# Recurrent and attention mixing layer with top-two expert routing

A Trainium2 kernel in raw Bass, and a series of changes to it. Each change is traced through the code, then its result is given.

The kernel runs in stages: `project_and_mix` writes `mixT`, `project_out` projects it and routes tokens, `plan_blocks` lays out expert blocks, `run_experts` computes them, and `combine` forms the output. Each stage gives every engine that it uses its own instruction queue, and hand-placed semaphores (`Signal` and `Chain`) order the queues. `project_out` walks 32 tiles of 128 tokens through two buffers, while SP loads, ScalarE and VectorE split fp32 operands into hi and lo parts, PE multiplies, and Pool folds squares and scatters token lists. `run_experts` loops over at most 24 iterations of four blocks, with two weight buffers chosen by the parity of the expert run. Dynamic counts such as `n_iter` are read from the plan table.

## The inputs

The reference program's inputs, by name, type and shape:

~~~text
x: float32 [1, 4096, 1024]
norm1_g: float32 [1, 1024]
w_in: float32 [1, 1024, 1792]
conv_w: float32 [1, 4, 512]
conv_b: float32 [1, 512]
w_rg: float32 [1, 8, 64, 64]
b_rg: float32 [1, 512]
w_ig: float32 [1, 8, 64, 64]
b_ig: float32 [1, 512]
lru_lambda: float32 [1, 512]
attn_sinks: float32 [1, 8]
rnn_out_g: float32 [1, 512]
attn_out_g: float32 [1, 512]
w_out: float32 [1, 1024, 1024]
norm2_g: float32 [1, 1024]
w_group_router: float32 [1, 1024, 4]
w_expert_router: float32 [1, 1024, 32]
w_gate: float32 [1, 32, 1024, 256]
w_up: float32 [1, 32, 1024, 256]
w_down: float32 [1, 32, 256, 1024]
final_g: float32 [1024]
~~~

## The kernel

This version passes the check below. Parts that the changes do not touch are left out, as marked.

~~~python
from contextlib import ExitStack
import numpy as np
import concourse.bass as bass
from concourse import mybir
ALU = mybir.AluOpType
ACT = mybir.ActivationFunctionType
AX = mybir.AxisListType
F32 = mybir.dt.float32
F32R = mybir.dt.float32r
BF16 = mybir.dt.bfloat16
I32 = mybir.dt.int32
U32 = mybir.dt.uint32
P = 128
D = 1024
KD = D // P
T = 4096
EPS = 1e-6
D_RNN = 512
RC = D_RNN // P
CONV = 4
LRU_C = 8.0
CHUNK = 64
HEADS, KV, HD = 8, 2, 64
G = HEADS // KV
D_ATTN = HEADS * HD
D_IN = 2 * D_RNN + D_ATTN + 2 * KV * HD
Q0, K0, V0 = 2 * D_RNN, 2 * D_RNN + D_ATTN, 2 * D_RNN + D_ATTN + KV * HD
GROUPS, EPG = 4, 8
E = GROUPS * EPG
TOP = 2
F = 256
FC = F // P
NEG = -1e30
TOK = 256
NG = T // TOK
TJ = TOK // P
NT = T // P
LIST = T + P
NB = T * TOP // P + E - 1
U_SHIFT = 2
U_BLK = 1 << U_SHIFT
NBLK = -(-NB // U_BLK) * U_BLK
GELU_K, GELU_C = (2 / np.pi) ** 0.5, 0.044715
class Signal:
    def __init__(self, ctx, nc, name, per, base=0, step=1):
        self.sem, self.per, self.base, self.step = ctx.enter_context(nc.semaphore(name)), per, base, step
    def wait(self, eng, g, n):
        value = (g * self.per + (self.base + n)) * self.step
        if not isinstance(value, int) or value > 0:
            eng.wait_ge(self.sem, value)
    def by(self, ins):
        ins.then_inc(self.sem, self.step)
class Chain:
    def __init__(self, ctx, nc, name, per=0):
        self.sem, self.per, self.before, self.n, self.g = ctx.enter_context(nc.semaphore(name)), per, 0, 0, None
    def step(self, ins):
        ins.then_inc(self.sem, 1)
        self.n += 1
# ... lines 59 to 62 left out
    def wait(self, eng):
        if self.g is None:
            eng.wait_ge(self.sem, self.before + self.n)
        else:
            eng.wait_ge(self.sem, self.g * self.per + (self.before + self.n))
# ... lines 68 to 71 left out
def project_and_mix(nc, x, norm1_g, w_in, conv_w, conv_b, w_rg, b_rg, w_ig, b_ig, lru_lambda, attn_sinks, mixT):
    with ExitStack() as ctx:
        def sb(name, shape, dt=F32):
            return ctx.enter_context(nc.sbuf_tensor(name, shape, dt))
        def ps(name, shape):
            return ctx.enter_context(nc.psum_tensor(name, shape, F32))
# ... lines 78 to 114 left out
        NCH = D_IN // P
        FIRST, REST = slice(Q0, D_IN), slice(0, Q0)
# ... lines 117 to 126 left out
        NQ = K0 - Q0
# ... lines 128 to 155 left out
        NCONST, CONST_STEPS = 5 + CONV + 4, 9
# ... lines 157 to 202 left out
        def _(pool):
            pool.memset(wg[:], 0.0).then_inc(gate_w_zero.sem, 1)
            pool.memset(ident[:], 0.0).then_inc(const_ready.sem, 1)
            pool.wait_ge(const_ready.sem, 1)
            pool.affine_select(out=ident[:], in_=ident[:], compare_op=ALU.not_equal, fill=1.0, base=0,
                               pattern=[[-1, P]], channel_multiplier=1).then_inc(const_ready.sem, 1)
            pool.memset(eps[:], EPS).then_inc(const_ready.sem, 1)
            for half in range(2):
                pool.wait_ge(const_ready.sem, 3 + half)
                pool.iota(pT[64 * half:64 * half + 64, 0, :].bitcast(I32), pattern=[[-1, P]], base=CHUNK,
                          channel_multiplier=1).then_inc(const_ready.sem, 1)
            pool.wait_ge(const_ready.sem, 5)
            for t in (xr, kT, vT, carry):
                pool.memset(t[:], 0.0).then_inc(const_ready.sem, 1)
            for dst, src in ((cb, conv_b), (brg, b_rg), (big, b_ig), (lam, lru_lambda)):
                pool.dma_start(dst[:], src[0].rearrange("(c p) -> p c", p=P),
                            allow_slow_non_contiguous=True).then_inc(consts_in.sem, 16)
            pool.dma_start(sink[:], attn_sinks[0].partition_broadcast(P)).then_inc(consts_in.sem, 16)
            for k in range(CONV):
                pool.dma_start(cw[:, k, :], conv_w[0, k].rearrange("(c p) -> p c", p=P),
                            allow_slow_non_contiguous=True).then_inc(consts_in.sem, 16)
            pool.wait_ge(gate_w_zero.sem, 1)
            for s, w in enumerate((w_rg, w_ig)):
                for half in range(2):
                    pool.dma_start(wg[64 * half:64 * half + 64, :, s, 64 * half:64 * half + 64],
                                w[0].rearrange("(c h) i o -> h i c o", h=2)[half]).then_inc(consts_in.sem, 16)
        @block.tensor
        def _(pe):
# ... lines 231 to 268 left out
            def gate(g, c):
# ... lines 270 to 273 left out
                gated.by(ins)
            pe.wait_ge(const_ready.sem, CONST_STEPS)
            for j in range(TJ):
                transpose_u(-1, j)
# ... lines 278 to 316 left out
        def _(a):
# ... lines 318 to 327 left out
            def split_hi(n, b, k, dst, src):
                return a.activation(dst(w_hi, k), src(b), ACT.Copy, scale=g1[:, bass.ds(k, 1)])
            a.wait_ge(const_ready.sem, CONST_STEPS)
            for j in range(TJ):
                square_x(-1, j)
# ... lines 333 to 432 left out
        def _(v):
            def chained(ins):
                step.step(ins)
                step.wait(v)
# ... lines 437 to 467 left out
            TERMS = 9
# ... lines 469 to 476 left out
            chained(v.tensor_scalar(neg_sink[:], sink[:], -1.0, None, ALU.mult))
            v.wait_ge(const_ready.sem, CONST_STEPS)
            chained(v.tensor_copy(pT[:, 1], pT[:, 0].bitcast(I32)))
            chained(v.tensor_scalar(pT[:, 2], pT[:, 1], -1.0, None, ALU.mult))
# ... lines 481 to 562 left out
def project_out(nc, x, mixT, rnn_out_g, attn_out_g, w_out, norm2_g, w_group_router, w_expert_router,
                h_rows, u_rows, lists, slots, seen_out):
    with ExitStack() as ctx:
        def sb(name, shape, dt=F32):
            return ctx.enter_context(nc.sbuf_tensor(name, shape, dt))
        def ps(name, shape):
            return ctx.enter_context(nc.psum_tensor(name, shape, F32))
# ... lines 570 to 572 left out
        R = GROUPS + E
# ... lines 574 to 606 left out
        LOGIT, RANK = 0, 64
# ... lines 608 to 626 left out
        ROUTE_STEPS, RANK_STEPS, NORM_STEPS = 14, 6, 2
        step = Chain(ctx, nc, "dve_step2", 2 * (ROUTE_STEPS + RANK_STEPS + NORM_STEPS))
        NCONST, CONST_STEPS = 3, 13
# ... lines 630 to 633 left out
        def _(sp):
            def load(i, b):
                mix_t = mix_cols[:, :, bass.ds(i * P, P)]
                sp.dma_start(mt[:, b], mix_t).then_inc(mix_in[b].sem, 16)
                sp.dma_start(xt[:, b], x_tiles[i]).then_inc(mix_in[b].sem, 16)
            pieces = [[(og[:, 0:RC], rnn_out_g[0].rearrange("(c p) -> p c", p=P))], []]
# ... lines 640 to 644 left out
            for v in range(KV):
                pieces[1].append((wst[64 * v:64 * v + 64, RC:],
                                  w_out[0, D_RNN:].rearrange("(v c d) n -> v d c n", v=KV, c=G)[v]))
            load(0, 0)
            for s in range(2):
                for dst, src in pieces[s]:
                    sp.dma_start(dst, src, allow_slow_non_contiguous=True).then_inc(w_half_in[s].sem, 16)
            load(1, 1)
            sp.dma_start(g2[:], norm2_g[0].partition_broadcast(P)).then_inc(consts_in.sem, 16)
            sp.dma_start(wr[:, :, 0:GROUPS], w_group_router[0].rearrange("(k p) e -> p k e", p=P),
                         allow_slow_non_contiguous=True).then_inc(consts_in.sem, 16)
            sp.dma_start(wr[:, :, GROUPS:], w_expert_router[0].rearrange("(k p) e -> p k e", p=P),
                         allow_slow_non_contiguous=True).then_inc(consts_in.sem, 16)
            sp.wait_ge(const_ready.sem, CONST_STEPS)
            sp.dma_start(lists.rearrange("(p n) one -> p (n one)", p=P), zeros[:]).then_inc(lists_zero.sem, 16)
            def tile(g, b):
                m_lo_done.wait(sp, g, b + 1)
# ... lines 662 to 664 left out
                if isinstance(g, int):
                    load((2 * g + b + 2) % NT, b)
                else:
                    load(sp.snap((g * 2 + (b + 2)) % NT), b)
                b_added.wait(sp, g, b + 1)
                sp.sem_inc(sp_begun.sem, 1)
# ... lines 671 to 676 left out
            with sp.Fori(1, NT // 2) as g:
                for b in range(2):
                    tile(g, b)
            sp.wait_ge(lists_zero.sem, 16)
            for b in range(2):
                sp.wait_ge(h_stored[b].sem, 16 * (NT // 2))
# ... lines 683 to 685 left out
        def _(pool):
            made = 0
            def then(ins):
                nonlocal made
                made += 1
                ins.then_inc(const_ready.sem, 1)
                pool.wait_ge(const_ready.sem, made)
# ... lines 693 to 702 left out
            then(pool.memset(lg[:], NEG))
            then(pool.memset(seen[:], 0.0))
            then(pool.memset(hsq[:], 0.0))
            then(pool.iota(iota_i[:], pattern=[[1, E]], base=0, channel_multiplier=0))
            then(pool.iota(tok0[:], pattern=[[P, 2]], base=0, channel_multiplier=1))
            assert made == CONST_STEPS
            pool.sem_inc(at_free.sem, 2)
            def fold(g, b):
                m_squared.wait(pool, g, b + 1)
                half_folded.by(pool.tensor_tensor(half_sum[:], sq[:, :, 0:RC // 2], sq[:, :, RC // 2:], ALU.add))
                half_folded.wait(pool, g, b + 1)
                summed.wait(pool, g, b)
                folded.by(pool.tensor_tensor(sq_sum[:], half_sum[:, :, 0], half_sum[:, :, 1], ALU.add))
# ... lines 716 to 725 left out
            fold(0, 0)
            def tile(g, b):
                t = 2 * g + b if isinstance(g, int) else 2
                fold(g, b + 1)
                if t >= 2:
                    scatter_done(g, b - 2)
                if t == 1:
                    pool.wait_ge(lists_zero.sem, 16)
                if t >= 1:
                    scatter(g, b - 1)
            for b in range(2):
                tile(0, b)
            with pool.Fori(1, NT // 2) as g:
                for b in range(2):
# ... lines 740 to 744 left out
        def _(pe):
            def product(dst, half, b, c0):
                for c in range(RC):
                    k = c0 + c
                    cut = bass.ts(half, N2)
                    ins = product3(pe, dst[:, half], m_hi[:, b, k], m_lo[:, b, k],
                                   o_hi[:, k, cut], o_lo[:, k, cut], c == 0, c == RC - 1)
                return ins
            def sum_squares(g, b):
                folded.wait(pe, g, b + 1)
                roots.wait(pe, g, b)
                for s in range(2):
                    ins = pe.matmul(sums[:, 2 * s:2 * s + 2], sq_sum[:, s], ones[:], start=True, stop=True)
                summed.by(ins)
# ... lines 759 to 768 left out
            def route(g, b):
                uT_done.wait(pe, g, b + 1)
                slots_done.wait(pe, g, b)
                for k in range(KD):
                    ins = pe.matmul(rt[:, LOGIT:LOGIT + R], uT[:, k], wr[:, k], start=(k == 0), stop=(k == KD - 1))
                routed.by(ins)
            pe.wait_ge(const_ready.sem, CONST_STEPS)
            sum_squares(0, 0)
            pe.wait_ge(o_lo_done.sem, RC)
            m_lo_done.wait(pe, 0, 1)
# ... lines 779 to 782 left out
            def tile(g, b):
                first = isinstance(g, int) and b == 0
                b_added.wait(pe, g, b)
                product(pb, 0, b, RC)
                if not first:
                    route(g, b - 1)
                b_done.by(product(pb, 1, b, RC))
                sum_squares(g, b + 1)
                m_lo_done.wait(pe, g, b + 2)
                a_added.wait(pe, g, b + 1)
                product(pa, 0, 1 - b, 0)
                a_done.by(product(pa, 1, 1 - b, 0))
                if not first:
                    rank(g, b - 1)
# ... lines 797 to 802 left out
            route(NT // 2 - 1, 1)
            rank(NT // 2 - 1, 1)
        @block.scalar
        def _(a):
            def split(g, b):
                mix_in[b % 2].wait(a, g, 1 + b // 2)
                folded.wait(a, g, b)
                m_squared.by(a.activation(sq[:].rearrange("p s c n -> p (s c) n"), mt[:, b % 2], ACT.Square))
                m_hi_done.by(a.activation(m_hi[:, b % 2], mt[:, b % 2], ACT.Copy))
            def root(g, b):
                summed.wait(a, g, b + 1)
                b_added.wait(a, g, b - 1)
                roots.by(a.activation(rab[:, b % 2], sums[:, 0:4:2], ACT.Sqrt, bias=epsc[:, 0:1], scale=1.0 / D_RNN))
            split(0, 0)
            for k in range(KD):
                if k % RC == 0:
                    a.wait_ge(w_half_in[k // RC].sem, 16 * (5, 4)[k // RC])
                o_hi_done.by(a.activation(o_hi[:, k], wst[:, k], ACT.Copy, scale=og[:, k:k + 1]))
                if k == RC - 1:
                    a.wait_ge(const_ready.sem, CONST_STEPS)
                    root(0, 0)
            def exps(g, b):
                group_max.wait(a, g, b + 1)
                group_exp.by(a.activation(pg[:], lg[:, 0:GROUPS], ACT.Exp, bias=ngm[:, 0:1], accum_out=gsum[:, 0:1]))
                expert_max.wait(a, g, b + 1)
                expert_exp.by(a.activation(ex[:], e8[:, 1:2], ACT.Exp, bias=nl[:, 0:1]))
            def tile(g, b):
                first = isinstance(g, int) and b == 0
                b_done.wait(a, g, b)
                split(g, b + 1)
                root(g, b + 1)
                b_added.wait(a, g, b + 1)
                u_ready.wait(a, g, b)
                h_squared.by(a.activation(hsq[:], ht[:, b], ACT.Square, accum_out=rh[:, 0:1]))
                h_squared.wait(a, g, b + 1)
                h_root.by(a.activation(rh[:, 1:2], rh[:, 0:1], ACT.Sqrt, bias=epsc[:, 0:1], scale=1.0 / D))
                if not first:
                    exps(g, b - 1)
                u_turned.wait(a, g, b + 1)
                uT_done.by(a.activation(uT[:], tps[:], ACT.Copy))
            for b in range(2):
                tile(0, b)
            with a.Fori(1, NT // 2) as g:
                for b in range(2):
                    tile(g, b)
            exps(NT // 2 - 1, 1)
        @block.vector
        def _(v):
            def chained(ins):
                step.step(ins)
                step.wait(v)
            def lower(g, b):
                m_hi_done.wait(v, g, b + 1)
                m_lo_done.by(v.tensor_tensor(m_lo[:, b % 2], mt[:, b % 2], m_hi[:, b % 2].bitcast(F32),
                                             ALU.subtract))
# ... lines 858 to 862 left out
            def choose(g, b):
# ... lines 864 to 884 left out
                step.step(v.tensor_scalar(hot[:, 0], iota_e[:], slot[:, 0:1], None, ALU.is_equal))
                chained(v.tensor_scalar(hot[:, 1], iota_e[:], slot[:, 1:2], None, ALU.is_equal))
                chosen_done.by(v.tensor_tensor(chosen[:], hot[:, 0], hot[:, 1], ALU.add))
            def place(g, b):
# ... lines 889 to 900 left out
                chained(v.tensor_copy(slots[:, bass.ds(g * 2 + b, 1)].rearrange("p one n -> p (one n)"), slot[:])
                        if not isinstance(g, int) else v.tensor_copy(slots[:, 2 * g + b], slot[:]))
                chained(v.tensor_copy(toki[par][:], tokf[:, par:par + 1]))
                step.step(v.tensor_scalar(tokf[:, par:par + 1], tokf[:, par:par + 1], 2.0 * P, None, ALU.add))
                slots_done.by(v.scalar_tensor_tensor(out=at[par][:], in0=slot[:, 0:2], scalar=float(LIST),
                                                     in1=slot[:, 2:4], op0=ALU.mult, op1=ALU.add))
            lower(0, 0)
            for k in range(KD):
                o_hi_done.wait(v, 0, k + 1)
                o_lo_done.by(v.scalar_tensor_tensor(out=o_lo[:, k], in0=wst[:, k], scalar=og[:, k:k + 1],
                                                    in1=o_hi[:, k].bitcast(F32), op0=ALU.mult, op1=ALU.subtract))
            v.wait_ge(const_ready.sem, CONST_STEPS)
            chained(v.tensor_copy(iota_e[:], iota_i[:]))
            chained(v.tensor_copy(tokf[:], tok0[:]))
            roots.wait(v, 0, 1)
            chained(v.reciprocal(rab[:, 0], rab[:, 0]))
            add_a(0, 0)
            v.wait_ge(consts_in.sem, 16 * NCONST)
            def tile(g, b):
                first = isinstance(g, int) and b == 0
                lower(g, b + 1)
                if not first:
                    choose(g, b - 1)
                b_done.wait(v, g, b + 1)
                a_added.wait(v, g, b + 1)
# ... lines 926 to 946 left out
            step.g, step.before, step.n = None, step.before + (NT // 2 - 1) * step.per, 0
            choose(NT // 2 - 1, 1)
            place(NT // 2 - 1, 1)
            step.wait(v)
            ranks_end.by(v.tensor_copy(seen_out[:], seen[:]))
EXPERT, NEXT, SPLIT, ROW, RUN, AFTER, LOAD, ITERS = range(8)
def plan_blocks(nc, seen, slots, plan_dram, plan, dest):
    with ExitStack() as ctx:
        def sb(name, shape, dt=F32):
            return ctx.enter_context(nc.sbuf_tensor(name, shape, dt))
        ones = sb("ones_p", [P, P], BF16)
        zero = sb("zero_p", [P, E])
        cnt_i, nb_i = sb("cnt_i", [P, E], I32), sb("nb_i", [P, E], I32)
        nb, end, start = sb("nb", [P, E]), sb("end", [P, E]), sb("start", [P, E])
        ie, io = sb("ie", [P, E], I32), sb("io", [P, E])
        ib, block_no = sb("ib", [P, 1], I32), sb("block_no", [P, 1])
        ends, past, hot, tmp = (sb(n, [P, E]) for n in ("ends", "past", "hot_p", "tmp"))
        col = sb("col", [P, 8])
        f = sb("f", [P, 12])
        iters = sb("iters", [P, 1], I32)
# ... lines 967 to 969 left out
        count = ctx.enter_context(nc.psum_tensor("count", [P, E], F32))
        const_ready, counted, planned = (Signal(ctx, nc, n, 0) for n in ("const_ready3", "counted", "planned"))
        out, back = Signal(ctx, nc, "plan_out", 0), Signal(ctx, nc, "plan_back", 0)
        step = Chain(ctx, nc, "dve_step3")
        block = ctx.enter_context(nc.Block())
        @block.gpsimd
        def _(pool):
            made = 0
            for make in (lambda: pool.memset(ones[:], 1.0), lambda: pool.memset(zero[:], 0.0),
                         lambda: pool.iota(ie[:], pattern=[[1, E]], base=0, channel_multiplier=0),
                         lambda: pool.iota(ib[:], pattern=[[1, 1]], base=0, channel_multiplier=1),
                         lambda: pool.memset(col[:], 0.0)):
                make().then_inc(const_ready.sem, 1)
                made += 1
                pool.wait_ge(const_ready.sem, made)
        @block.tensor
        def _(pe):
            pe.wait_ge(const_ready.sem, 5)
            pe.matmul(count[:], ones[:], seen[:], start=True, stop=True).then_inc(counted.sem, 1)
        @block.vector
        def _(v):
            def chained(ins):
                step.step(ins)
                step.wait(v)
# ... lines 994 to 1006 left out
            chained(v.tensor_scalar(col[:, EXPERT:EXPERT + 1], f[:, 0:1], float(E - 1), None, ALU.min))
            chained(v.tensor_scalar(hot[:], io[:], col[:, EXPERT:EXPERT + 1], None, ALU.is_equal))
            chained(v.tensor_tensor(tmp[:], hot[:], start[:], ALU.mult))
            total(f[:, 1:2], tmp[:])
# ... lines 1011 to 1013 left out
            total(f[:, 3:4], past[:])
            chained(v.tensor_scalar(col[:, NEXT:NEXT + 1], f[:, 3:4], float(E - 1), None, ALU.min))
            chained(v.tensor_scalar(hot[:], io[:], f[:, 3:4], None, ALU.is_equal))
            chained(v.tensor_tensor(tmp[:], hot[:], end[:], ALU.mult))
            total(f[:, 8:9], tmp[:])
            chained(v.tensor_scalar(past[:], end[:], f[:, 8:9], None, ALU.is_le))
            total(f[:, 9:10], past[:])
            chained(v.tensor_scalar(col[:, AFTER:AFTER + 1], f[:, 9:10], float(E - 1), None, ALU.min))
            chained(v.tensor_tensor(f[:, 4:5], block_no[:], f[:, 1:2], ALU.is_equal))
            chained(v.tensor_tensor(f[:, 5:6], block_no[:], end[:, E - 1:E], ALU.is_lt))
            chained(v.tensor_tensor(f[:, 4:5], f[:, 4:5], f[:, 5:6], ALU.mult))
            chained(v.tensor_scalar(f[:, 5:6], f[:, 3:4], float(E), None, ALU.is_lt))
            chained(v.tensor_tensor(col[:, SPLIT:SPLIT + 1], f[:, 4:5], f[:, 5:6], ALU.mult))
            chained(v.tensor_scalar(f[:, 5:6], f[:, 9:10], float(E), None, ALU.is_lt))
            chained(v.tensor_tensor(col[:, LOAD:LOAD + 1], col[:, SPLIT:SPLIT + 1], f[:, 5:6], ALU.mult))
            chained(v.tensor_tensor(f[:, 6:7], block_no[:], f[:, 1:2], ALU.subtract))
            chained(v.tensor_scalar(f[:, 6:7], f[:, 6:7], float(T // P), float(P), ALU.min, ALU.mult))
            chained(v.scalar_tensor_tensor(out=col[:, ROW:ROW + 1], in0=col[:, EXPERT:EXPERT + 1], scalar=float(LIST), in1=f[:, 6:7],
                                           op0=ALU.mult, op1=ALU.add))
            chained(v.tensor_scalar(tmp[:], nb[:], 0.0, None, ALU.is_gt))
            total(f[:, 6:7], tmp[:])
            chained(v.tensor_scalar(f[:, 6:7], f[:, 6:7], -1.0, None, ALU.add))
            chained(v.tensor_tensor(tmp[:], tmp[:], ends[:], ALU.mult))
            total(f[:, 7:8], tmp[:])
            chained(v.tensor_tensor(col[:, RUN:RUN + 1], f[:, 7:8], f[:, 6:7], ALU.min))
            chained(v.tensor_scalar(iters[:], end[:, E - 1:E], float(U_BLK - 1), None, ALU.add))
            chained(v.tensor_scalar(iters[:], iters[:], U_SHIFT, None, ALU.arith_shift_right))
            chained(v.tensor_copy(col[:, ITERS:ITERS + 1], iters[:]))
            planned.by(v.tensor_copy(tab[:], col[:]))
            sl = slots[:].rearrange("p t (s k) -> p t s k", k=TOP)
            chained(v.tensor_copy(row[:].rearrange("p (t k) -> p t k", k=TOP), sl[:, :, 0]))
            chained(v.tensor_tensor(big[:], row[:].unsqueeze(2).to_broadcast([P, NT * TOP, E]),
                                    io[:].unsqueeze(1).to_broadcast([P, NT * TOP, E]), ALU.is_equal))
            chained(v.tensor_tensor(big[:], big[:], start[:].unsqueeze(1).to_broadcast([P, NT * TOP, E]), ALU.mult))
            chained(v.tensor_reduce(row[:], big[:], AX.X, ALU.add))
# ... lines 1049 to 1051 left out
        def _(sp):
            sp.wait_ge(planned.sem, 1)
            sp.dma_start(plan_dram, tab[:]).then_inc(out.sem, 16)
            sp.wait_ge(out.sem, 16)
            sp.dma_start(plan[0:1, :], plan_dram.rearrange("(a b) c -> a (b c)", a=1)).then_inc(back.sem, 16)
            sp.wait_ge(back.sem, 16)
def run_experts(nc, plan, lists, u_rows, w_gate, w_up, w_down, y_rows):
    with ExitStack() as ctx:
        def sb(name, shape, dt=F32):
            return ctx.enter_context(nc.sbuf_tensor(name, shape, dt))
        def ps(name, shape):
            return ctx.enter_context(nc.psum_tensor(name, shape, F32))
        U = U_BLK
        NI = NBLK // U
# ... lines 1066 to 1082 left out
        GU_PARTS, DN_PARTS = 4, FC
        KS = KD // GU_PARTS
# ... lines 1085 to 1102 left out
        wd_rows = w_down[0].rearrange("e (c p) n -> e p c n", p=P)
        def planned(eng, blk, c, top, low=0):
            at = bass.ds(blk, 1) if not isinstance(blk, int) else slice(blk, blk + 1)
            return eng.value_load(plan_rows[:, at, c], min_val=low, max_val=top)
        def iterations(eng):
            return planned(eng, 0, ITERS, NI, T * TOP // P // U)
        def part(w, buf, k, n):
            return w[:, bass.ds(buf, 1), k:k + n].rearrange("p one k n -> p (one k) n")
        def row(w, buf, k, cut):
            return w[:, bass.ds(buf, 1), k, cut].rearrange("p one n -> p (one n)")
        @block.sync
        def _(sp):
            def load_index(blk, b):
                start = planned(sp, blk, ROW, E * LIST - P)
                idx_in[b].by(sp.dma_start(idx[b][:], lists[bass.ds(start, P), :]))
            def load_weights(e):
                for dst, src in ((gu_raw[:, :, 0:F], wg_rows), (gu_raw[:, :, F:], wu_rows), (dn_raw[:], wd_rows)):
                    sp.dma_start(dst, src[e]).then_inc(raw_in.sem, 16)
            for b in range(2):
                load_index(b, b)
            load_weights(planned(sp, 0, EXPERT, E - 1))
            for b in range(2, U):
                load_index(b, b)
            second = planned(sp, 0, NEXT, E - 1)
            sp.wait_ge(gu_lo_done.sem, GU_PARTS)
            sp.wait_ge(dn_lo_done.sem, DN_PARTS)
            sp.sem_inc(begun.sem, 1)
            load_weights(second)
            for b in range(U):
                sp.sem_inc(y_stored[b].sem, 16)
            sp.wait_ge(const_ready.sem, 3)
            n_iter = iterations(sp)
            with sp.Fori(0, NI) as g:
                with sp.If(g < n_iter):
                    for b in range(U):
                        gathered[b].wait(sp, g, 0)
                        sp.sem_inc(begun.sem, 1)
                        load_index(g * U + (b + U), b)
                        for n in range(2):
                            y_taken[n].wait(sp, g, b + 1)
                        sp.sem_inc(begun.sem, 1)
                        y_stored[b].by(sp.dma_start(y_blocks[g * U + b], ys[:, b]))
                        load = planned(sp, g * U + b, LOAD, 1)
                        with sp.If(load):
                            run, after = planned(sp, g * U + b, RUN, E - 1), planned(sp, g * U + b, AFTER, E - 1)
                            sp.wait_ge(gu_lo_done.sem, run * GU_PARTS + 2 * GU_PARTS)
                            sp.wait_ge(dn_lo_done.sem, run * DN_PARTS + 2 * DN_PARTS)
                            sp.sem_inc(begun.sem, 1)
                            load_weights(after)
                with sp.If(g + n_iter < NI):
                    unused = sp.snap((g + n_iter) % NI)
                    for b in range(U):
                        sp.dma_start(y_blocks[unused * U + b], no_rows[:]).then_inc(filled.sem, 16)
                with sp.Else():
                    sp.sem_inc(filled.sem, 16 * U)
            sp.wait_ge(filled.sem, 16 * U * NI)
            for b in range(U):
                sp.wait_ge(y_stored[b].sem, n_iter * 16 + 16)
                sp.wait_ge(idx_in[b].sem, n_iter * 16 + 16)
                sp.sem_inc(begun.sem, 1)
        @block.gpsimd
        def _(pool):
            pool.memset(idn[:], 0.0).then_inc(const_ready.sem, 1)
            pool.wait_ge(const_ready.sem, 1)
            pool.affine_select(out=idn[:], in_=idn[:], compare_op=ALU.not_equal, fill=1.0, base=0,
                               pattern=[[-1, P]], channel_multiplier=1).then_inc(const_ready.sem, 1)
            pool.wait_ge(const_ready.sem, 2)
            pool.memset(no_rows[:], 0.0).then_inc(const_ready.sem, 1)
            def gather(b):
                pool.sem_inc(begun.sem, 1)
                gathered[b].by(pool.indirect_dma_start(xg[b][:], None, u_rows,
                                                       bass.IndirectOffsetOnAxis(ap=idx[b][:, 0:1], axis=0)))
            def split_dn_lo(run, buf):
                for c in range(DN_PARTS):
                    pool.wait_ge(dn_hi_done.sem, run * DN_PARTS + (c + 1))
                    pool.tensor_tensor(part(dn_lo, buf, c, 1), dn_raw[:, c:c + 1],
                                       part(dn_hi, buf, c, 1).bitcast(F32), ALU.subtract
                                       ).then_inc(dn_lo_done.sem, 1)
            for b in range(U):
                idx_in[b].wait(pool, -1, 1)
                gather(b)
            split_dn_lo(0, 0)
            n_iter = iterations(pool)
            with pool.Fori(0, NI) as g:
                with pool.If(g < n_iter):
                    for b in range(U):
                        idx_in[b].wait(pool, g, 1)
                        turned.wait(pool, g, b - 1)
                        gather(b)
                        split = planned(pool, g * U + b, SPLIT, 1)
                        with pool.If(split):
                            run = planned(pool, g * U + b, RUN, E - 1)
                            split_dn_lo(run + 1, pool.snap((run + 1) % 2, min_val=0, max_val=1))
            for b in range(U):
                pool.wait_ge(gathered[b].sem, n_iter * 16 + 16)
                pool.sem_inc(begun.sem, 1)
        @block.tensor
        def _(pe):
            def turn(g, b):
# ... lines 1202 to 1204 left out
                turned.by(ins)
            def gate_up(b, buf, k0):
                for k in range(k0, k0 + KD // 2):
                    ins = product3(pe, gu[b % 2][:], x_hi[:, b % 2, k], x_lo[:, b % 2, k],
                                   row(gu_hi, buf, k, slice(0, 2 * F)), row(gu_lo, buf, k, slice(0, 2 * F)),
                                   k == 0, k == KD - 1)
                return ins
# ... lines 1212 to 1219 left out
            with pe.Fori(0, NI) as g:
                with pe.If(g < n_iter):
                    for b in range(U):
# ... lines 1223 to 1235 left out
                        gated.by(gate_up(b + 1, nbuf, KD // 2))
                        pe.wait_ge(dn_lo_done.sem, run * DN_PARTS + DN_PARTS)
                        h_lo_done.wait(pe, g, b + 1)
                        for n in range(2):
                            y_taken[n].wait(pe, g, b)
                            cut = slice(n * (D // 2), (n + 1) * (D // 2))
                            for c in range(FC):
                                ins = product3(pe, yp[n][:], h_hi[:, c], h_lo[:, c], row(dn_hi, buf, c, cut),
                                               row(dn_lo, buf, c, cut), c == 0, c == FC - 1)
                            down_done.by(ins)
                        run, buf = nrun, nbuf
        @block.scalar
        def _(a):
            def take_x(b):
                x_hi_done.by(a.activation(x_hi[:, b % 2], tps[:], ACT.Copy))
            def split_gu_hi(buf):
                for n in range(GU_PARTS):
                    a.activation(part(gu_hi, buf, n * KS, KS), gu_raw[:, n * KS:(n + 1) * KS], ACT.Copy
                                 ).then_inc(gu_hi_done.sem, 1)
            def split_dn_hi(buf):
                for c in range(DN_PARTS):
                    a.activation(part(dn_hi, buf, c, 1), dn_raw[:, c:c + 1], ACT.Copy).then_inc(dn_hi_done.sem, 1)
            for b in range(2):
                a.wait_ge(turned.sem, b + 1)
                take_x(b)
            a.wait_ge(raw_in.sem, 48)
            split_gu_hi(0)
            split_dn_hi(0)
            a.sem_inc(y_taken[0].sem, 1)
            n_iter = iterations(a)
            with a.Fori(0, NI) as g:
                with a.If(g < n_iter):
                    for b in range(U):
                        split = planned(a, g * U + b, SPLIT, 1)
                        gated.wait(a, g, b)
                        silu_done.by(a.activation(act_g[:], gu[b % 2][:, 0:F], ACT.Silu))
                        h_turned.wait(a, g, b + 1)
                        h_hi_done.by(a.activation(h_hi[:], hp[:], ACT.Copy))
                        turned.wait(a, g, b + 1)
                        take_x(b)
                        with a.If(split):
                            run = planned(a, g * U + b, RUN, E - 1)
                            other = a.snap((run + 1) % 2, min_val=0, max_val=1)
                            a.wait_ge(raw_in.sem, run * 48 + 96)
                            down_done.wait(a, g, 2 * b)
                            split_gu_hi(other)
                        down_done.wait(a, g, 2 * b + 1)
                        y_stored[b].wait(a, g, 0)
                        y_taken[0].by(a.activation(ys[:, b, 0:D // 2], yp[0][:], ACT.Copy))
                        with a.If(split):
                            run = planned(a, g * U + b, RUN, E - 1)
                            split_dn_hi(a.snap((run + 1) % 2, min_val=0, max_val=1))
        @block.vector
        def _(v):
            def take_x(g, b):
                x_hi_done.wait(v, g, b + 1 - 2)
                x_lo_done.by(v.tensor_tensor(x_lo[:, b % 2], tps[:], x_hi[:, b % 2].bitcast(F32), ALU.subtract))
            def split_gu_lo(run, buf):
                for n in range(GU_PARTS):
                    v.wait_ge(gu_hi_done.sem, run * GU_PARTS + (n + 1))
                    v.tensor_tensor(part(gu_lo, buf, n * KS, KS), gu_raw[:, n * KS:(n + 1) * KS],
                                    part(gu_hi, buf, n * KS, KS).bitcast(F32), ALU.subtract
                                    ).then_inc(gu_lo_done.sem, 1)
            for b in range(2):
                take_x(0, b)
            split_gu_lo(0, 0)
            v.sem_inc(y_taken[1].sem, 1)
            n_iter = iterations(v)
            with v.Fori(0, NI) as g:
                with v.If(g < n_iter):
                    for b in range(U):
                        split = planned(v, g * U + b, SPLIT, 1)
                        silu_done.wait(v, g, b + 1)
                        hid_done.by(v.tensor_tensor(hid[:], act_g[:], gu[b % 2][:, F:], ALU.mult))
                        h_hi_done.wait(v, g, b + 1)
                        h_lo_done.by(v.tensor_tensor(h_lo[:], hp[:], h_hi[:].bitcast(F32), ALU.subtract))
                        take_x(g, b + 2)
                        with v.If(split):
                            run = planned(v, g * U + b, RUN, E - 1)
                            split_gu_lo(run + 1, v.snap((run + 1) % 2, min_val=0, max_val=1))
                        down_done.wait(v, g, 2 * b + 2)
                        y_stored[b].wait(v, g, 0)
                        y_taken[1].by(v.tensor_copy(ys[:, b, D // 2:], yp[1][:]))
def combine(nc, h_rows, y_rows, slots, dest, final_g, out):
    with ExitStack() as ctx:
        def sb(name, shape, dt=F32):
            return ctx.enter_context(nc.sbuf_tensor(name, shape, dt))
        def sig(name, per=2, base=0, step=1):
            return Signal(ctx, nc, name, per, base, step)
        NBUF = 4
# ... lines 1326 to 1340 left out
        STEPS = 3
# ... lines 1342 to 1344 left out
        NI = NT // NBUF
        @block.sync
        def _(sp):
            sp.dma_start(fg[:], final_g.partition_broadcast(P)).then_inc(consts_in.sem, 16)
            for b in range(NBUF):
                sp.sem_inc(stored[b].sem, 16)
            with sp.Fori(0, NI) as g:
                for b in range(NBUF):
                    stored[b].wait(sp, g, 0)
                    sp.sem_inc(begun.sem, 1)
                    h_in[b].by(sp.dma_start(ht[b][:], h_tiles[g * NBUF + b]))
            for b in range(NBUF):
                sp.wait_ge(stored[b].sem, 16 * (NI + 1))
        @block.gpsimd
        def _(pool):
            pool.memset(eps[:], EPS).then_inc(const_ready.sem, 1)
            with pool.Fori(0, NI) as g:
                for b in range(NBUF):
                    scaled.wait(pool, g, b + 1 - NBUF)
                    index_done[b].by(pool.tensor_copy(at[b][:], dest[:, bass.ds(g * NBUF + b, 1)]
                                                      .rearrange("p one k -> p (one k)")))
                    index_done[b].wait(pool, g, 1)
                    pool.sem_inc(begun.sem, 1)
                    for k in range(TOP):
                        pool.indirect_dma_start(y[b][k][:], None, y_rows,
                                                bass.IndirectOffsetOnAxis(ap=at[b][:, k:k + 1], axis=0)
                                                ).then_inc(y_in[b].sem, 16)
        @block.scalar
        def _(a):
            a.wait_ge(const_ready.sem, 1)
            with a.Fori(0, NI) as g:
                for b in range(NBUF):
                    summed.wait(a, g, b + 1)
                    squared.by(a.activation(sq[b % 2][:], ht[b][:], ACT.Square, accum_out=r[:, b:b + 1]))
                    squared.wait(a, g, b + 1)
                    rooted.by(a.activation(r[:, b:b + 1], r[:, b:b + 1], ACT.Sqrt, bias=eps[:, 0:1], scale=1.0 / D))
                    if b > 0:
                        scaled.wait(a, g, b)
                        stored[b - 1].by(a.dma_start(out_tiles[g * NBUF + (b - 1)], ht[b - 1][:]))
                scaled.wait(a, g, NBUF)
                stored[NBUF - 1].by(a.dma_start(out_tiles[g * NBUF + (NBUF - 1)], ht[NBUF - 1][:]))
        @block.vector
        def _(v):
            def chained(ins):
                step.step(ins)
                step.wait(v)
            v.wait_ge(consts_in.sem, 16)
            v.sem_inc(scaled.sem, NBUF)
            with v.Fori(0, NI) as g:
                step.enter(g)
                def add(b):
                    h_in[b].wait(v, g, 1)
                    y_in[b].wait(v, g, 1)
                    chained(v.tensor_copy(wt[:, b], slots[:, bass.ds(g * NBUF + b, 1), 4:6]
                                          .rearrange("p one k -> p (one k)")))
                    chained(v.scalar_tensor_tensor(out=ht[b][:], in0=y[b][0][:], scalar=wt[:, b, 0:1],
                                                   in1=ht[b][:], op0=ALU.mult, op1=ALU.add))
                    summed.by(v.scalar_tensor_tensor(out=ht[b][:], in0=y[b][1][:], scalar=wt[:, b, 1:2],
                                                     in1=ht[b][:], op0=ALU.mult, op1=ALU.add))
                def scale(b):
                    rooted.wait(v, g, b + 1)
                    chained(v.reciprocal(r[:, b:b + 1], r[:, b:b + 1]))
                    scaled.by(v.scalar_tensor_tensor(out=ht[b][:], in0=ht[b][:], scalar=r[:, b:b + 1], in1=fg[:],
                                                     op0=ALU.mult, op1=ALU.mult))
                for b in range(NBUF):
                    add(b)
                    if b > 0:
                        scale(b - 1)
                scale(NBUF - 1)
                step.leave()
def build(nc, x, out, norm1_g, w_in, conv_w, conv_b, w_rg, b_rg, w_ig, b_ig, lru_lambda, attn_sinks,
          rnn_out_g, attn_out_g, w_out, norm2_g, w_group_router, w_expert_router, w_gate, w_up, w_down, final_g):
    def dram(name, shape, dt=F32):
        return nc.dram_tensor(name, shape, dt).ap()
# ... lines 1419 to 1425 left out
    with (nc.sbuf_tensor("slots", [P, NT, 3 * TOP], F32) as slots,
          nc.sbuf_tensor("dest", [P, NT, TOP], U32) as dest):
        with (nc.sbuf_tensor("seen_out", [P, E], BF16) as seen,
              nc.sbuf_tensor("plan", [1, P * 8], I32) as plan):
# ... lines 1430 to 1434 left out
_INS = ['x', 'norm1_g', 'w_in', 'conv_w', 'conv_b', 'w_rg', 'b_rg', 'w_ig', 'b_ig', 'lru_lambda', 'attn_sinks',
        'rnn_out_g', 'attn_out_g', 'w_out', 'norm2_g', 'w_group_router', 'w_expert_router', 'w_gate', 'w_up',
        'w_down', 'final_g']
def kernel(**inputs):
# ... lines 1439 to 1442 left out
    for name in _INS:
        a = np.ascontiguousarray(inputs[name])
        arrays[f"in_{name}"] = a
        aps[name] = nc.dram_tensor(f"in_{name}", a.shape, mybir.dt.from_np(a.dtype), kind="ExternalInput").ap()
    x = aps.pop("x")
    out = nc.dram_tensor("out_dram", (1, T, D), F32, kind="ExternalOutput").ap()
# ... lines 1449 to 1452 left out
~~~

## The check

Each version is built for the chip and then run in the instruction-level simulator with its race detector on. The run must end, and the outputs must be finite and agree with the reference within bounds. A version can fail by a data race (a PSUM bank conflict among them), a semaphore race, a deadlock, NaN or inf, wrong values, a read of memory that it has not written, or a refusal by the build. The simulator fills memory that was never written with NaN and refuses most reads of bytes that still belong to an earlier tile.

## Change 1, to the kernel above

~~~diff
--- before.py
+++ after.py
@@ -649,6 +649,8 @@
             for s in range(2):
                 for dst, src in pieces[s]:
                     sp.dma_start(dst, src, allow_slow_non_contiguous=True).then_inc(w_half_in[s].sem, 16)
+                if s == 0:
+                    load(0, 0)
             load(1, 1)
             sp.dma_start(g2[:], norm2_g[0].partition_broadcast(P)).then_inc(consts_in.sem, 16)
             sp.dma_start(wr[:, :, 0:GROUPS], w_group_router[0].rearrange("(k p) e -> p k e", p=P),
@@ -706,6 +708,7 @@
             then(pool.iota(iota_i[:], pattern=[[1, E]], base=0, channel_multiplier=0))
             then(pool.iota(tok0[:], pattern=[[P, 2]], base=0, channel_multiplier=1))
             assert made == CONST_STEPS
+            pool.wait_ge(lists_zero.sem, 16)
             pool.sem_inc(at_free.sem, 2)
             def fold(g, b):
                 m_squared.wait(pool, g, b + 1)
~~~

The change issues `load(0, 0)` again after the first group of weight pieces, beside the call already ahead of the loop, and makes the Pool queue wait on `lists_zero` before it increments `at_free`. Two things are to be checked: whether each `mix_in[0]` wait implies that `mt[:, 0]` and `xt[:, 0]` hold the tile then read, and whether `lists_zero` can reach 16 before `fold(0, 0)` runs.

`load` issues two DMAs on SP's queue, into `mt[:, b]` and `xt[:, b]`, each adding 16 to `mix_in[b].sem`. After the first `load(0, 0)` come the five DMAs of `pieces[0]` and then the second `load(0, 0)`, with no wait among them. The Trainium skill's DMA page says that on one engine's queue a later write may finish before an earlier one, and that only a wait on the first DMA's semaphore orders them. The second write of `mt[:, 0]` therefore races with the first.

Both carry tile 0, so on a chip that overlap alone leaves the right bytes. The surplus 32 on `mix_in[0]` does not stay harmless: `split(0, 2)` waits for `1 + b // 2` = 2 loads and can pass on the duplicate. The write race is met first, in the prologue.

SP issues the `lists_zero` DMA once `const_ready` is 13. Pool has made all 13 before its new wait, so that wait is met. The unordered writes to `mt` remain.

Verdict: it fails with a data race.

Result: the version failed with a data race.

~~~text
RaceCondition: Single-core race (core 0)
WRITE(mt) without proper synchronization with prior op WRITE(mt) that updates mix_in0 to 16, but this WRITE only waited on mix_in0 >= 0. Both are SDMA packets (numbered per (queue, engine) ring, over the whole run, in the order their producers registered them): prior is packets on HWDGE queue of SP (qSPDynamicHW) engines 0,1,2,3,4,5,6,7,8,9,10,11,12,13,14,15 (#83 on engine 0); current is packets on HWDGE queue of SP (qSPDynamicHW) engines 0,1,2,3,4,5,6,7,8,9,10,11,12,13,14,15 (#90 on engine 0): same ring (engine 0), but no packet from #83 up to (not including) #90 carries DMB or WB, and a bit  [cut]
[cut]
~~~

## Change 2, to the kernel above

~~~diff
--- before.py
+++ after.py
@@ -806,14 +806,13 @@
         def _(a):
             def split(g, b):
                 mix_in[b % 2].wait(a, g, 1 + b // 2)
+                m_hi_done.by(a.activation(m_hi[:, b % 2], mt[:, b % 2], ACT.Copy))
                 folded.wait(a, g, b)
                 m_squared.by(a.activation(sq[:].rearrange("p s c n -> p (s c) n"), mt[:, b % 2], ACT.Square))
-                m_hi_done.by(a.activation(m_hi[:, b % 2], mt[:, b % 2], ACT.Copy))
             def root(g, b):
                 summed.wait(a, g, b + 1)
                 b_added.wait(a, g, b - 1)
                 roots.by(a.activation(rab[:, b % 2], sums[:, 0:4:2], ACT.Sqrt, bias=epsc[:, 0:1], scale=1.0 / D_RNN))
-            split(0, 0)
             for k in range(KD):
                 if k % RC == 0:
                     a.wait_ge(w_half_in[k // RC].sem, 16 * (5, 4)[k // RC])
~~~

The change puts the `m_hi` copy ahead of the `folded` wait and the square inside `split`, and deletes the scalar queue's `split(0, 0)` call. Two things are to be checked: whether `m_hi[:, b % 2]` is free of matmul reads when the copy writes it, and whether `m_squared` and `m_hi_done` reach the first counts that `fold(0, 0)` and `lower(0, 0)` await.

In `tile(g, b)`, with t = 2g + b, the scalar queue waits for `b_done` t before `split(g, b + 1)`. The slot written there held tile t - 1, whose last matmul reads are in the `product(pb, 1, b, RC)` that raises `b_done` to t. The Trainium skill's TensorE page says matmuls complete in program order, so the `m_hi` slot is free when the copy writes it.

Only `split` raises `m_squared` and `m_hi_done`. With `split(0, 0)` gone, the first call is `split(0, 1)` in `tile(0, 0)`, behind the `o_hi` loop. At k = 3 that loop calls `root(0, 0)`, which waits for `summed` 1. PE's `sum_squares(0, 0)` raises `summed` but waits for `folded` 1. Pool's `fold(0, 0)` raises `folded` but waits for `m_squared` 1. That count is 0, and its next increment stands behind `root(0, 0)` on the scalar queue.

The circle is closed. The vector queue also stops in `lower(0, 0)` on `m_hi_done` 1, so `m_lo_done` stays 0 and SP's `tile` waits on it for ever.

Verdict: it deadlocks.

Result: the version deadlocked.

~~~text
DeadlockException: Deadlock detected!
simulate(): machine quiescent with 39 timeline(s) still parked — deadlock:
  core 0 I-2372: parked on SemWait { wait: SyncWait { sync_type: semaphore, id: 160, ant_name: Some("m_lo_done"), wait_mode: sem_ge_imm, wait_value: Some(1), wait_reg: None }, receive_overhead_ns: 0 }
  core 0 I-2500: parked on SemWait { wait: SyncWait { sync_type: semaphore, id: 159, ant_name: Some("m_squared"), wait_mode: sem_ge_imm, wait_value: Some(1), wait_reg: None }, receive_overhead_ns: 35 }
  core 0 I-2502: parked on DeviceAcquire { device: Engine { engine: Pool, component: WAIT_STAGE }, role: OTHER, parts: DeviceParts { mask: 65535, mode: 0 } }
  core 0 I-2504: parked on DeviceAcquire { device: Engine { engine: Pool, component: WAIT_STAGE }, role: OTHER, parts: DeviceParts { mask: 65535, mode: 0 } }
[cut]
~~~

## Change 3, to the kernel above

~~~diff
--- before.py
+++ after.py
@@ -729,8 +729,6 @@
                 fold(g, b + 1)
                 if t >= 2:
                     scatter_done(g, b - 2)
-                if t == 1:
-                    pool.wait_ge(lists_zero.sem, 16)
                 if t >= 1:
                     scatter(g, b - 1)
             for b in range(2):
@@ -786,8 +784,8 @@
                 product(pb, 0, b, RC)
                 if not first:
                     route(g, b - 1)
+                sum_squares(g, b + 1)
                 b_done.by(product(pb, 1, b, RC))
-                sum_squares(g, b + 1)
                 m_lo_done.wait(pe, g, b + 2)
                 a_added.wait(pe, g, b + 1)
                 product(pa, 0, 1 - b, 0)
~~~

The change removes the Pool queue's `lists_zero` wait ahead of the first `scatter`, and moves `sum_squares(g, b + 1)` ahead of the second `pb` product and its `b_done`. Two things are to be checked: whether the zeros are in `lists` before `scatter(0, 0)` writes there, and whether the `folded` and `roots` waits in `sum_squares` can be met without the `b_done` that now follows.

SP issues the DMA of zeros into `lists` ahead of all its `tile` calls. Pool's `tile(0, 1)` runs `fold(0, 2)` before `scatter(0, 0)`, and that fold waits for `m_squared` 3. The third increment comes from the scalar queue's `split(0, 2)`, which waits on `mix_in[0]` for the second load, issued by SP's `tile(0, 0)` after the zeros. That load spans 128 partitions and so runs on all 16 DMA engines. The Trainium skill's DMA page says an engine's semaphore write lands only after every earlier write from that engine. The zeros have landed when Pool reaches the scatter.

With t = 2g + b, `sum_squares(g, b + 1)` needs `folded` t + 2 and `roots` t + 1. The fold needs `summed` t + 1, from the previous `sum_squares`, and `m_squared` t + 2, from a `split` behind `b_done` t. The root ran one scalar tile earlier, or in the prologue for t = 0, behind `b_added` t - 1. PE raised `b_done` t in its previous tile, so neither wait needs count t + 1.

Verdict: it passes the check.

Result: the version passed the check.
